# Two-layer trunk: gated convolution and spatial mixing, attention, squared-ReLU MLPs

A Trainium2 kernel in Tile, and a series of changes to it. Each change is traced through the code, then its result is given.

The kernel carries 256 tokens of width 2048 in `x_sb` through a convolution and spatial-gating mixer, a squared-ReLU MLP, causal attention and a second MLP. `load_chunk` brings weights in by DMA, and ScalarE and VectorE split them into `F32R` high and low parts; `unit` and `unit_t` accumulate three partial products over four chunks in PSUM. Activations are held transposed in pairs of tags "h" (four slots) and "a" (five slots), while PSUM tags "acc" and "tp" have four one-bank slots each. `norm_block` defers the transposes of a block by appending to `pending`, and the following unit runs them at its second chunk. Dependencies between engines and the reuse of slots are tracked from the tile accesses, so no semaphore is written by hand.

## The inputs

The reference program's inputs, by name, type and shape:

~~~text
x: float32 [1, 256, 2048]
mix_norm: float32 [2, 2048]
ffn_norm: float32 [2, 2048]
w_in: float32 [1, 2048, 5120]
conv_w: float32 [1, 1024, 3]
sgu_gain: float32 [1, 1024]
w_s: float32 [1, 8, 128, 128]
b_s: float32 [1, 8, 128]
w_mix_out: float32 [1, 2048, 2048]
w_qkv: float32 [1, 2048, 6144]
q_gain: float32 [1, 128]
k_gain: float32 [1, 128]
w_attn_out: float32 [1, 2048, 2048]
w_up: float32 [2, 2048, 8192]
w_down: float32 [2, 8192, 2048]
~~~

## The kernel

This version passes the check below.

~~~python
import math
from contextlib import ExitStack
import concourse.bass as bass
import concourse.tile as tile
from concourse import mybir
from concourse.masks import make_identity
from concourse._compat import with_exitstack
F32 = mybir.dt.float32
F32R = mybir.dt.float32r
I32 = mybir.dt.int32
AF = mybir.ActivationFunctionType
ALU = mybir.AluOpType
AX = mybir.AxisListType
P = 128
T = 256
NT = T // P
D = 2048
NB = 512
G = NB // P
NJ = D // NB
HEADS = 16
EPS = 1e-6
MASKED = -1e30
C_MIXG, C_FFNG, C_BS, C_CONV, C_QG, C_KG, C_END = 0, 32, 64, 72, 96, 97, 98
@with_exitstack
def trunk_kernel(ctx: ExitStack, tc, x, xT, vecs, sgu_gain, wsT, w_in, w_mix, w_qkv, w_ao, w_up, w_dn, out):
    nc = tc.nc
    pool = lambda name, bufs=1, **kw: ctx.enter_context(tc.tile_pool(name=name, bufs=bufs, **kw))
    const = pool("const")
    raws = pool("raws", 3)
    parts = pool("parts", 5)
    acts = pool("acts", 4)
    work = pool("work", 2)
    small = pool("small", 4)
    psum = pool("psum", 4, space=bass.MemoryType.PSUM)
    idle = lambda: None
    pending = []
    def load_chunk(src, first=False):
        raw = first_raw if first else raws.tile([P, G, NB], F32, name="raw")
        if not first:
            nc.sync.dma_start(raw, src)
        got = []
        for h in range(2):
            hi = parts.tile([P, 2, NB], F32R, name="whi")
            lo = parts.tile([P, 2, NB], F32R, name="wlo")
            for a, b in ((0, 1), (1, 2)) if first else ((0, 2),):
                w = raw[:, 2 * h + a:2 * h + b]
                nc.scalar.activation(hi[:, a:b], w, AF.Copy)
                nc.vector.tensor_tensor(lo[:, a:b], w, hi[:, a:b].bitcast(F32), ALU.subtract)
            got += [(hi[:, 0], lo[:, 0]), (hi[:, 1], lo[:, 1])]
        return got
    def unit(acts_t, src, order=(0, 1, 2, 3), first=False, last=False, behind=()):
        ps = [psum.tile([P, NB], F32, name=f"acc{t}", tag="acc") for t in range(NT)]
        for n, c in enumerate(order):
            if callable(acts_t[c]):
                acts_t[c] = acts_t[c]()
            chunk = load_chunk(src[c], first and n == 0)
            for later in behind[n:n + 1]:
                later()
            if n == 1 and pending:
                pending.pop()()
            ahi, alo = parts_of(acts_t[c])
            if last and n == G - 1:
                steps = [(k, t, term) for t in range(NT) for k in range(G) for term in range(3)]
            else:
                steps = [(k, t, term) for k in range(G) for term in range(3) for t in range(NT)]
            for k, t, term in steps:
                hi, lo = chunk[k]
                held, streamed = ((ahi, hi), (ahi, lo), (alo, hi))[term]
                start = n == 0 and k == 0 and term == 0
                stop = n == G - 1 and k == G - 1 and term == 2
                nc.tensor.matmul(ps[t], held[:, k, t * P:(t + 1) * P], streamed, start=start, stop=stop)
        return ps
    def unit_t(acts_t, src, behind=()):
        ps = [psum.tile([P, 2, T], F32, name=f"up{i}", tag="acc") for i in range(2)]
        for c in range(G):
            chunk = load_chunk(src[c])
            for later in behind[c:c + 1]:
                later()
            if c == 1 and pending:
                pending.pop()()
            xhi, xlo = parts_of(acts_t[c])
            for k, (hi, lo) in enumerate(chunk):
                for term in range(3):
                    held, streamed = ((hi, xhi), (hi, xlo), (lo, xhi))[term]
                    start = c == 0 and k == 0 and term == 0
                    stop = c == G - 1 and k == G - 1 and term == 2
                    for f in range(G):
                        nc.tensor.matmul(ps[f // 2][:, f % 2], held[:, f * P:(f + 1) * P], streamed[:, k],
                                         start=start and f % 2 == 0, stop=stop, skip_group_check=True)
        return ps
    def act_pair(tag):
        return acts.tile([P, G, 2, T], F32R, name=tag, tag=tag, bufs=4 if tag == "h" else 5)
    def parts_of(pair):
        return pair[:, :, 0], pair[:, :, 1]
    def split(pair, at, src):
        hi, lo = parts_of(pair)
        nc.scalar.activation(hi[at], src, AF.Copy)
        nc.vector.tensor_tensor(lo[at], src, hi[at].bitcast(F32), ALU.subtract)
    def split_scaled(pair, k, src, scale):
        hi, lo = parts_of(pair)
        nc.scalar.activation(hi[:, k], src, AF.Copy, scale=scale)
        nc.vector.scalar_tensor_tensor(lo[:, k], src, scale, hi[:, k].bitcast(F32), ALU.mult, ALU.subtract)
    def tps():
        return psum.tile([P, NB], F32, name="tp", tag="tp")
    def rsqrt_(v, n, name):
        y = small.tile([P, n], F32, name=name)
        a = small.tile([P, n], F32, name=name + "a")
        h = small.tile([P, n], I32, name=name + "i")
        nc.vector.tensor_scalar(h, v.bitcast(I32), 1, None, ALU.logical_shift_right)
        nc.vector.tensor_scalar(y.bitcast(I32), h, -1.0, float(0x5F3759DF), ALU.mult, ALU.add)
        nc.vector.tensor_scalar(v, v, -0.5, None, ALU.mult)
        for _ in range(3):
            nc.vector.tensor_tensor(a, y, y, ALU.mult)
            nc.vector.tensor_tensor(a, a, v, ALU.mult)
            nc.vector.scalar_tensor_tensor(y, a, 1.5, y, ALU.add, ALU.mult)
        return y
    first_raw = raws.tile([P, G, NB], F32, name="raw")
    vec = const.tile([P, C_END], F32, name="vec")
    warm = small.tile([P, 1], F32, name="warm")
    nc.vector.memset(warm, 0.0)
    nc.scalar.activation(warm, warm, AF.Copy)
    nc.scalar.dma_start(vec, vecs)
    ident = const.tile([P, P], F32, name="ident")
    make_identity(nc, ident)
    ones = const.tile([P, P], F32, name="ones")
    nc.vector.memset(ones, 1.0)
    x_sb = [const.tile([P, D], F32, name=f"x{t}") for t in range(NT)]
    wsT_sb = work.tile([P, 8, P], F32, name="wsT_sb", tag="B", bufs=1)
    sg = work.tile([P, 1024], F32, name="sg", tag="A", bufs=1)
    def load_x(j):
        for t in range(NT):
            cols = slice(j * NB, (j + 1) * NB)
            nc.sync.dma_start(x_sb[t][:, cols], x[t * P:(t + 1) * P, cols])
    def load_sgu():
        nc.sync.dma_start(wsT_sb, wsT)
        nc.sync.dma_start(sg, bass.AP(tensor=sgu_gain.tensor, offset=sgu_gain.offset, ap=[[0, P], [1, 1024]]))
        nc.gpsimd.affine_select(out=wsT_sb, in_=wsT_sb, pattern=[[0, 8], [1, P]], compare_op=ALU.is_ge,
                                fill=0.0, base=0, channel_multiplier=-1)
    def stats(ss, j):
        for t in range(NT):
            junk = work.tile([P, NB], F32, name="junk")
            xb = x_sb[t][:, j * NB:(j + 1) * NB]
            nc.vector.scalar_tensor_tensor(junk, xb, 1.0, xb, ALU.mult, ALU.mult, accum_out=ss[:, t, j:j + 1])
    def rstd_of(ss):
        v = small.tile([P, NT], F32, name="var")
        nc.vector.tensor_reduce(v, ss, AX.X, ALU.add)
        nc.vector.tensor_scalar(v, v, 1.0 / D, EPS, ALU.mult, ALU.add)
        return rsqrt_(v, NT, "rstd")
    def norm_block(hT, j, ss, gcol):
        stats(ss, j)
        pending.append(lambda: turn_block(hT, j, gcol))
    def turn_block(hT, j, gcol):
        pair = act_pair("h")
        for half in range(2):
            tp = tps()
            for i in range(2):
                for t in range(NT):
                    c = j * NB + (2 * half + i) * P
                    nc.tensor.transpose(tp[:, i * T + t * P:i * T + (t + 1) * P], x_sb[t][:, c:c + P], ident)
            for i in range(2):
                k = 2 * half + i
                g = gcol + j * G + k
                split_scaled(pair, k, tp[:, i * T:(i + 1) * T], vec[:, g:g + 1])
        hT[j] = pair
    def transposed(src):
        tiles = []
        for half in range(2):
            tp = tps()
            for i in range(2):
                for t in range(NT):
                    c = (2 * half + i) * P
                    nc.tensor.transpose(tp[:, i * T + t * P:i * T + (t + 1) * P], src[t][:, c:c + P], ident)
            tiles.append(tp)
        return tiles
    def split_transposed(src):
        pair = act_pair("a")
        for half, tp in enumerate(transposed(src)):
            split(pair, (slice(None), slice(2 * half, 2 * half + 2)), tp.rearrange("p (k t) -> p k t", k=2))
        return pair
    def scaled(ps, rstd, name, func=AF.Copy, bufs=2):
        got = []
        both = work.tile([P, NT, NB], F32, name=name, tag=name, bufs=bufs)
        for t in range(NT):
            s = both[:, t]
            nc.scalar.activation(s, ps[t], func, scale=rstd[:, t:t + 1])
            got.append(s)
        return got
    def new_ss():
        return small.tile([P, NT, NJ], F32, name="ss")
    def first_block(j):
        xt = acts.tile([P, G, T], F32, name="xt", tag="a", bufs=5)
        if j == 0:
            for k in range(G):
                nc.sync.dma_start(xt[:, k], xT[:, k])
                if k == 0:
                    nc.sync.dma_start(first_raw[:, 0], w_in[2][0][:, 0])
            for k in range(1, G):
                nc.sync.dma_start(first_raw[:, k], w_in[2][0][:, k])
        else:
            nc.sync.dma_start(xt, xT[:, j * G:(j + 1) * G])
        pair = act_pair("h")
        for k in range(G):
            g = C_MIXG + j * G + k
            split_scaled(pair, k, xt[:, k], vec[:, g:g + 1])
        return pair
    hT = [lambda j=j: first_block(j) for j in range(NJ)]
    mixed_in = [None] * 4
    tail = ()
    for half in range(2):
        ps_c = unit(hT, w_in[2 + half], first=half == 0, behind=tail)
        ps_x = unit(hT, w_in[4 + half], behind=[lambda j=j: load_x(j) for j in range(NJ)] if half == 0 else ())
        if half == 0:
            load_sgu()
            ss = new_ss()
            for j in range(NJ):
                stats(ss, j)
            rstd = rstd_of(ss)
        gc = scaled(ps_c, rstd, "gc")
        for t in range(NT):
            nc.vector.scalar_tensor_tensor(gc[t], ps_x[t], rstd[:, t:t + 1], gc[t], ALU.mult, ALU.mult)
        yp = work.tile([P, G, T + 2], F32, name="yp", tag="C", bufs=1)
        conv = work.tile([P, G, T], F32, name="conv", tag="E", bufs=1)
        nc.gpsimd.memset(yp[:, :, 0:2], 0.0)
        def convolve():
            for h2, tp in enumerate(transposed(gc)):
                nc.scalar.activation(yp[:, 2 * h2:2 * h2 + 2, 2:], tp.rearrange("p (k t) -> p k t", k=2), AF.Copy)
            for k in range(G):
                cw = C_CONV + 3 * (half * G + k)
                nc.vector.tensor_scalar(conv[:, k], yp[:, k, 0:T], vec[:, cw:cw + 1], None, ALU.mult)
                for tap in (1, 2):
                    nc.vector.scalar_tensor_tensor(conv[:, k], yp[:, k, tap:tap + T], vec[:, cw + tap:cw + tap + 1],
                                                   conv[:, k], ALU.mult, ALU.add)
        gb = scaled(unit(hT, w_in[half], behind=(idle, convolve)), rstd, "gc")
        def gate():
            for h2, tp in enumerate(transposed(gb)):
                at = conv[:, 2 * h2:2 * h2 + 2]
                nc.vector.tensor_tensor(at, tp.rearrange("p (k t) -> p k t", k=2), at, ALU.mult)
            mixed_in[half] = act_pair("a")
            split(mixed_in[half], (slice(None),), conv)
        v = scaled(unit(hT, w_in[8 + half], behind=(idle, gate)), rstd, "F", AF.Gelu_apprx_tanh, bufs=1)
        v2 = small.tile([P, NT, G], F32, name="v2")
        for t in range(NT):
            junk = work.tile([P, NB], F32, name="junk")
            nc.vector.tensor_tensor(junk, v[t], v[t], ALU.mult)
            nc.vector.tensor_reduce(v2[:, t], junk.rearrange("p (g d) -> p g d", g=G), AX.X, ALU.add)
        v2 = v2.rearrange("p t g -> p (t g)")
        nc.vector.tensor_scalar(v2, v2, 1.0 / P, EPS, ALU.mult, ALU.add)
        rv = rsqrt_(v2, NT * G, "rv")
        for t in range(NT):
            for k in range(G):
                g = half * G + k
                cols = slice(k * P, (k + 1) * P)
                nc.vector.scalar_tensor_tensor(v[t][:, cols], v[t][:, cols], rv[:, t * G + k:t * G + k + 1],
                                               sg[:, g * P:(g + 1) * P], ALU.mult, ALU.mult)
        mix = work.tile([P, NT, NB], F32, name="mix", bufs=1)
        def mix_tokens():
            for t in range(NT):
                m = tps()
                for k in range(G):
                    cols = slice(k * P, (k + 1) * P)
                    nc.tensor.matmul(m[:, cols], wsT_sb[:, half * G + k], v[t][:, cols], start=True, stop=True)
                for k in range(G):
                    b = C_BS + half * G + k
                    cols = slice(k * P, (k + 1) * P)
                    nc.vector.tensor_scalar(mix[:, t, cols], m[:, cols], vec[:, b:b + 1], None, ALU.add)
        u = scaled(unit(hT, w_in[6 + half], behind=(idle, idle, mix_tokens)), rstd, "gc", AF.Gelu_apprx_tanh)
        for t in range(NT):
            nc.vector.tensor_tensor(u[t], u[t], mix[:, t], ALU.mult)
        def turn(half=half, u=u):
            mixed_in[2 + half] = split_transposed(u)
        tail = (idle, turn)
    def project(acts_t, w, order, gcol, behind=()):
        ss = new_ss()
        hT = [None] * NJ
        for j in range(NJ):
            ps = unit(acts_t, w[j], order, behind=behind if j == 0 else ())
            for t in range(NT):
                xb = x_sb[t][:, j * NB:(j + 1) * NB]
                nc.vector.tensor_tensor(xb, ps[t], xb, ALU.add)
            norm_block(hT, j, ss, gcol)
        return hT, rstd_of(ss)
    def mlp(layer, hT, rstd, gcol):
        aT = {}
        rows = work.tile([P, T], F32, name="rows", tag="C", bufs=1)
        def spread():
            tp = tps()
            for t in range(NT):
                held = work.tile([P, P], F32, name="held", tag="qT")
                nc.vector.tensor_scalar(held, ones, rstd[:, t:t + 1], None, ALU.mult)
                nc.tensor.matmul(tp[:, t * P:(t + 1) * P], held, ident, start=True, stop=True)
            nc.scalar.activation(rows, tp[:, :T], AF.Copy)
        def up(j):
            pair = act_pair("a")
            got = unit_t(hT, w_up[layer, j], (idle, idle, spread) if j == 0 else ())
            for half in range(2):
                r = work.tile([P, 2, T], F32, name="r")
                nc.vector.scalar_tensor_tensor(r, got[half], 0.0, rows.unsqueeze(1).broadcast_to([P, 2, T]),
                                               ALU.max, ALU.mult)
                nc.scalar.activation(r, r, AF.Square)
                split(pair, (slice(None), slice(2 * half, 2 * half + 2)), r)
            aT[j] = pair
        ss = new_ss()
        nxt = [None] * NJ
        done = 0
        for s in range(4):
            while done < min(16, 4 * s + 5):
                up(done)
                done += 1
            for j in range(NJ):
                last = s == 3 and j == NJ - 1 and gcol is None
                ps = unit([aT[4 * s + c] for c in range(4)], w_dn[layer, s, j], last=last)
                for t in range(NT):
                    w = NB // 2 if last and t == NT - 1 else NB
                    for a in range(0, NB, w):
                        cols = slice(j * NB + a, j * NB + a + w)
                        xb = x_sb[t][:, cols]
                        nc.vector.tensor_tensor(xb, ps[t][:, a:a + w], xb, ALU.add)
                        if s == 3 and gcol is None:
                            nc.sync.dma_start(out[t * P:(t + 1) * P, cols], xb)
                if s == 3 and gcol is not None:
                    norm_block(nxt, j, ss, gcol)
        return (nxt, rstd_of(ss)) if gcol is not None else None
    hT, rstd = project(mixed_in, w_mix, (0, 2, 1, 3), C_FFNG, tail)
    hT, rstd = mlp(0, hT, rstd, C_MIXG + 16)
    scale = P ** -0.5
    SEG = ((0, P), (P, P + T))
    dist = const.tile([P, P + T], F32, name="dist")
    for t, (a, b) in enumerate(SEG):
        nc.gpsimd.iota(dist[:, a:b], pattern=[[1, b - a]], base=-t * P, channel_multiplier=-1,
                       allow_small_or_imprecise_dtypes=True)
        nc.gpsimd.affine_select(out=dist[:, a:b], in_=dist[:, a:b], pattern=[[-1, b - a]], compare_op=ALU.is_ge,
                                fill=MASKED, base=t * P, channel_multiplier=1)
    def head_norm(ps, rstd, gain, tag):
        q = scaled(ps, rstd, "gc")
        q2 = small.tile([P, NT, G], F32, name="v2")
        for t in range(NT):
            junk = work.tile([P, NB], F32, name="junk")
            nc.vector.tensor_tensor(junk, q[t], q[t], ALU.mult)
            nc.vector.tensor_reduce(q2[:, t], junk.rearrange("p (g d) -> p g d", g=G), AX.X, ALU.add)
        q2 = q2.rearrange("p t g -> p (t g)")
        nc.vector.tensor_scalar(q2, q2, 1.0 / P, EPS, ALU.mult, ALU.add)
        rq = rsqrt_(q2, NT * G, "rv")
        for t in range(NT):
            for k in range(G):
                cols = slice(k * P, (k + 1) * P)
                nc.vector.tensor_scalar(q[t][:, cols], q[t][:, cols], rq[:, t * G + k:t * G + k + 1], None, ALU.mult)
        def flip():
            qT = work.tile([P, G, T], F32, name="qT", tag=tag, bufs=1)
            for half, tp in enumerate(transposed(q)):
                nc.scalar.activation(qT[:, 2 * half:2 * half + 2], tp.rearrange("p (k t) -> p k t", k=2), AF.Copy,
                                     scale=gain)
            return qT
        return flip
    def scores(hg, qT, kT):
        s = work.tile([P, G, P + T], F32, name="s", tag="A", bufs=1)
        mx = small.tile([P, NT, G], F32, name="mx")
        sm = small.tile([P, NT, G], F32, name="sm")
        for k in range(G):
            slope = 2.0 ** (-8.0 * (hg * G + k + 1) / HEADS)
            tp = tps()
            for t, (a, b) in enumerate(SEG):
                nc.tensor.matmul(tp[:, a:b], qT[:, k, t * P:(t + 1) * P], kT[:, k, 0:b - a], start=True, stop=True)
            nc.vector.scalar_tensor_tensor(s[:, k], dist, slope / scale, tp[:, :P + T], ALU.mult, ALU.add)
        for t, (a, b) in enumerate(SEG):
            nc.vector.tensor_reduce(mx[:, t], s[:, :, a:b], AX.X, ALU.max)
        nc.vector.tensor_scalar(mx, mx, -scale, None, ALU.mult)
        for k in range(G):
            for t, (a, b) in enumerate(SEG):
                nc.scalar.activation(s[:, k, a:b], s[:, k, a:b], AF.Exp, bias=mx[:, t, k:k + 1], scale=scale,
                                     accum_out=sm[:, t, k:k + 1])
        nc.vector.reciprocal(sm, sm)
        for k in range(G):
            for t, (a, b) in enumerate(SEG):
                nc.vector.tensor_scalar(s[:, k, a:b], s[:, k, a:b], sm[:, t, k:k + 1], None, ALU.mult)
        return s
    def attend(s, v):
        def turn(k):
            tp = tps()
            for n, a in enumerate((0, P, 2 * P)):
                nc.tensor.transpose(tp[:, n * P:(n + 1) * P], s[:, k, a:a + P], ident)
            pT = work.tile([P, T + P], F32, name="pT")
            nc.scalar.activation(pT, tp[:, :T + P], AF.Copy)
            return pT
        pair = act_pair("a")
        pTs = [turn(0), turn(1)]
        for half in range(2):
            po = tps()
            for i in range(2):
                k = 2 * half + i
                pT = pTs[k]
                cols = slice(k * P, (k + 1) * P)
                nc.tensor.matmul(po[:, i * T:(i + 1) * T], v[0][:, cols], pT[:, 0:T], start=True, stop=False)
                nc.tensor.matmul(po[:, i * T + P:(i + 1) * T], v[1][:, cols], pT[:, T:T + P], start=False, stop=True)
                if half == 0:
                    pTs.append(turn(k + 2))
            split(pair, (slice(None), slice(2 * half, 2 * half + 2)), po.rearrange("p (k t) -> p k t", k=2))
        return pair
    oT = [None] * 4
    tail = [idle] * G
    for hg in range(4):
        got = {}
        def flip_q():
            got["qT"] = flip()
        def flip_k():
            got["kT"] = flip()
        def softmax():
            got["s"] = scores(hg, got["qT"], got["kT"])
        flip = head_norm(unit(hT, w_qkv[hg], behind=tail), rstd, vec[:, C_QG:C_QG + 1], "B")
        flip = head_norm(unit(hT, w_qkv[4 + hg], behind=(idle, idle, flip_q)), rstd, vec[:, C_KG:C_KG + 1], "C")
        v = scaled(unit(hT, w_qkv[8 + hg], behind=(idle, idle, flip_k, softmax)), rstd, "E", bufs=1)
        def put(hg=hg, got=got, v=v):
            oT[hg] = attend(got["s"], v)
        tail = (idle, put)
    hT, rstd = project(oT, w_ao, (0, 1, 2, 3), C_FFNG + 16, tail)
    mlp(1, hT, rstd, None)
def kernel(**inputs):
    import numpy as np
    import concourse.bacc as bacc
    from concourse.bass_utils import run_bass_kernel_spmd as run
    a = {k: np.asarray(v) for k, v in inputs.items()}
    def blocks(w):
        k, n = w.shape
        w = w.reshape(k // D, 4, G, P, n // NB, NB).transpose(0, 4, 1, 3, 2, 5)
        return np.ascontiguousarray(w)
    x = a["x"].reshape(T, D)
    rows = lambda v, n: v.reshape(n, P).T
    vecs = np.concatenate([
        rows(a["mix_norm"], 32), rows(a["ffn_norm"], 32), a["b_s"][0].T,
        a["conv_w"][0].reshape(8, P, 3).transpose(1, 0, 2).reshape(P, 24),
        rows(a["q_gain"], 1), rows(a["k_gain"], 1)], axis=1)
    laid = {
        "x": x,
        "xT": x.T.reshape(D // P, P, T).transpose(1, 0, 2),
        "vecs": vecs,
        "sgu_gain": a["sgu_gain"],
        "wsT": a["w_s"][0].transpose(2, 0, 1),
        "w_in": blocks(a["w_in"][0])[0],
        "w_mix": blocks(a["w_mix_out"][0])[0],
        "w_qkv": blocks(a["w_qkv"][0])[0],
        "w_ao": blocks(a["w_attn_out"][0])[0],
        "w_up": np.stack([blocks(w)[0] for w in a["w_up"]]),
        "w_dn": np.stack([blocks(w) for w in a["w_down"]]),
    }
    nc = bacc.Bacc("TRN2", target_bir_lowering=False, num_devices=1)
    arrays, args = {}, []
    for name, v in laid.items():
        v = np.ascontiguousarray(v)
        arrays[f"in_{name}"] = v
        args.append(nc.dram_tensor(f"in_{name}", v.shape, mybir.dt.from_np(v.dtype), kind="ExternalInput").ap())
    args.append(nc.dram_tensor("out_dram", (T, D), F32, kind="ExternalOutput").ap())
    with tile.TileContext(nc) as tc:
        trunk_kernel(tc, *args)
    r = run(nc, [arrays], core_ids=[0])
    return r.results[0]["out_dram"].reshape(1, T, D)
~~~

## The check

Each version is built for the chip and then run in the instruction-level simulator with its race detector on. The run must end, and the outputs must be finite and agree with the reference within bounds. A version can fail by a data race (a PSUM bank conflict among them), a semaphore race, a deadlock, NaN or inf, wrong values, a read of memory that it has not written, or a refusal by the build. The simulator fills memory that was never written with NaN and refuses most reads of bytes that still belong to an earlier tile. Tile gives a tile its slot at its first write; tiles of one tag take their slots in the order in which the code first writes them, while other ready work may be reordered; a deadlock over slots is found when the kernel is built.

## Change 1, to the kernel above

~~~diff
--- before.py
+++ after.py
@@ -71,23 +71,21 @@
                 stop = n == G - 1 and k == G - 1 and term == 2
                 nc.tensor.matmul(ps[t], held[:, k, t * P:(t + 1) * P], streamed, start=start, stop=stop)
         return ps
-    def unit_t(acts_t, src, behind=()):
-        ps = [psum.tile([P, 2, T], F32, name=f"up{i}", tag="acc") for i in range(2)]
+    def unit_t(acts_t, src):
+        ps = [psum.tile([P, 2, T], F32, name=f"up{f}", tag="acc" if f < 2 else "tp") for f in range(G)]
         for c in range(G):
             chunk = load_chunk(src[c])
-            for later in behind[c:c + 1]:
-                later()
             if c == 1 and pending:
                 pending.pop()()
-            xhi, xlo = parts_of(acts_t[c])
+            both = acts_t[c]
             for k, (hi, lo) in enumerate(chunk):
-                for term in range(3):
-                    held, streamed = ((hi, xhi), (hi, xlo), (lo, xhi))[term]
-                    start = c == 0 and k == 0 and term == 0
-                    stop = c == G - 1 and k == G - 1 and term == 2
-                    for f in range(G):
-                        nc.tensor.matmul(ps[f // 2][:, f % 2], held[:, f * P:(f + 1) * P], streamed[:, k],
-                                         start=start and f % 2 == 0, stop=stop, skip_group_check=True)
+                start, stop = c == 0 and k == 0, c == G - 1 and k == G - 1
+                for f in range(G):
+                    nc.tensor.matmul(ps[f], hi[:, f * P:(f + 1) * P], both[:, k], start=start, stop=False,
+                                     skip_group_check=True)
+                for f in range(G):
+                    nc.tensor.matmul(ps[f][:, 0], lo[:, f * P:(f + 1) * P], both[:, k, 0], start=False, stop=stop,
+                                     skip_group_check=True)
         return ps
     def act_pair(tag):
         return acts.tile([P, G, 2, T], F32R, name=tag, tag=tag, bufs=4 if tag == "h" else 5)
@@ -123,8 +121,6 @@
     nc.scalar.dma_start(vec, vecs)
     ident = const.tile([P, P], F32, name="ident")
     make_identity(nc, ident)
-    ones = const.tile([P, P], F32, name="ones")
-    nc.vector.memset(ones, 1.0)
     x_sb = [const.tile([P, D], F32, name=f"x{t}") for t in range(NT)]
     wsT_sb = work.tile([P, 8, P], F32, name="wsT_sb", tag="B", bufs=1)
     sg = work.tile([P, 1024], F32, name="sg", tag="A", bufs=1)
@@ -282,22 +278,18 @@
         return hT, rstd_of(ss)
     def mlp(layer, hT, rstd, gcol):
         aT = {}
-        rows = work.tile([P, T], F32, name="rows", tag="C", bufs=1)
-        def spread():
-            tp = tps()
-            for t in range(NT):
-                held = work.tile([P, P], F32, name="held", tag="qT")
-                nc.vector.tensor_scalar(held, ones, rstd[:, t:t + 1], None, ALU.mult)
-                nc.tensor.matmul(tp[:, t * P:(t + 1) * P], held, ident, start=True, stop=True)
-            nc.scalar.activation(rows, tp[:, :T], AF.Copy)
+        rstd2 = small.tile([P, NT], F32, name="rstd2")
+        nc.vector.tensor_tensor(rstd2, rstd, rstd, ALU.mult)
         def up(j):
             pair = act_pair("a")
-            got = unit_t(hT, w_up[layer, j], (idle, idle, spread) if j == 0 else ())
+            got = unit_t(hT, w_up[layer, j])
             for half in range(2):
                 r = work.tile([P, 2, T], F32, name="r")
-                nc.vector.scalar_tensor_tensor(r, got[half], 0.0, rows.unsqueeze(1).broadcast_to([P, 2, T]),
-                                               ALU.max, ALU.mult)
-                nc.scalar.activation(r, r, AF.Square)
+                for f in range(2):
+                    ps = got[2 * half + f]
+                    nc.scalar.activation(r[:, f], ps[:, 1], AF.Copy)
+                    nc.vector.tensor_tensor(r[:, f], ps[:, 0], r[:, f], ALU.add)
+                nc.vector.scalar_tensor_tensor(r, r, 0.0, r, ALU.max, ALU.mult)
                 split(pair, (slice(None), slice(2 * half, 2 * half + 2)), r)
             aT[j] = pair
         ss = new_ss()
@@ -315,7 +307,7 @@
                     for a in range(0, NB, w):
                         cols = slice(j * NB + a, j * NB + a + w)
                         xb = x_sb[t][:, cols]
-                        nc.vector.tensor_tensor(xb, ps[t][:, a:a + w], xb, ALU.add)
+                        nc.vector.scalar_tensor_tensor(xb, ps[t][:, a:a + w], rstd2[:, t:t + 1], xb, ALU.mult, ALU.add)
                         if s == 3 and gcol is None:
                             nc.sync.dma_start(out[t * P:(t + 1) * P, cols], xb)
                 if s == 3 and gcol is not None:
~~~

The change gives each `unit_t` block four PSUM tiles, streams both halves of an activation pair in one matmul, and moves the `rstd` scaling from `up` to the down projection's residual add as `rstd2`. Two things are to be checked: whether the "tp" slots serve both `unit_t` and the `turn_block` popped at `c == 1`, and whether `rstd2` scales each token's contribution exactly as squared `rows` did.

`psum` gives each tag four one-bank slots. `unit_t` first writes `up0` and `up1` in "acc" and `up2` and `up3` in "tp" at `c == 0`. The `turn_block` popped at `c == 1` calls `tps()` twice, so "tp" needs at most 2 + 2 = 4 slots. Only `up(0)` of each `mlp` meets that pop. Earlier "tp" tiles have their readers earlier in the code, none waiting for this unit, so their slots come free.

Each `ps[f]` starts its own bank over 512 columns, `lo` adds to `ps[f][:, 0]`, and `up` sums both halves, so the three products remain. That add takes one PSUM operand, the limit that the Trainium skill's "PSUM — Partial Sum Buffer" sets for VectorE.

`r` becomes relu(z)·z = relu(z)². Formerly column t of `rows` held token t's rstd, and the square gave rstd²·relu(z)². The down matmul sums over features, so a token's factor passes through it. Row p of `ps[t]` is token 128t + p, and `rstd2[:, t:t + 1]` multiplies that row for every `s` before the add to `xb`.

Verdict: it passes the check.

Result: the version passed the check.

## Change 2, on top of change 1

~~~diff
--- before.py
+++ after.py
@@ -137,7 +137,7 @@
         for t in range(NT):
             junk = work.tile([P, NB], F32, name="junk")
             xb = x_sb[t][:, j * NB:(j + 1) * NB]
-            nc.vector.scalar_tensor_tensor(junk, xb, 1.0, xb, ALU.mult, ALU.mult, accum_out=ss[:, t, j:j + 1])
+            nc.scalar.activation(junk, xb, AF.Square, accum_out=ss[:, t, j:j + 1])
     def rstd_of(ss):
         v = small.tile([P, NT], F32, name="var")
         nc.vector.tensor_reduce(v, ss, AX.X, ALU.add)
@@ -202,6 +202,7 @@
         return pair
     hT = [lambda j=j: first_block(j) for j in range(NJ)]
     mixed_in = [None] * 4
+    sums_in = {}
     tail = ()
     for half in range(2):
         ps_c = unit(hT, w_in[2 + half], first=half == 0, behind=tail)
~~~

The change computes the row sums of squares in `stats` with a ScalarE `AF.Square` activation and its `accum_out`, and adds an empty dictionary `sums_in`. Two things are to be checked: whether `accum_out` leaves exactly the block's sum in `ss[:, t, j:j + 1]` without depending on earlier contents, and whether the activation reads `xb` only after its load or residual add has written it.

`ss` comes from `new_ss()` with no memset, and `stats` names `ss[:, t, j:j + 1]` only as an output. ScalarE's accumulator output is the fp32 sum of the results along the free dimension, here 512 squares. `scores` uses the same form: `sm` is never cleared, `AF.Exp` writes it through `accum_out`, and `reciprocal` reads it, so the output replaces what the column held. Two values of `t` and four of `j` write all eight columns before `tensor_reduce(v, ss, AX.X, ALU.add)` reads them.

`xb` is first written by the DMAs of `load_x`, which the code places inside the `ps_x` unit, above the `stats` loop. In `project` and `mlp` the VectorE residual add precedes `norm_block`. The activation names the same `x_sb` columns, so the tracked read-after-write gives ScalarE a wait on that writer. The next residual add into those columns waits for this read in turn. `junk` has no reader here, so its slot is released after the activation. Every edge points backward in the code, so no circle forms; `sums_in` is an unused dictionary.

Verdict: it passes the check.

Result: the version passed the check.

## Change 3, on top of change 1

~~~diff
--- before.py
+++ after.py
@@ -28,11 +28,15 @@
     pool = lambda name, bufs=1, **kw: ctx.enter_context(tc.tile_pool(name=name, bufs=bufs, **kw))
     const = pool("const")
     raws = pool("raws", 3)
-    parts = pool("parts", 5)
+    parts = pool("parts", 6)
     acts = pool("acts", 4)
-    work = pool("work", 2)
     small = pool("small", 4)
     psum = pool("psum", 4, space=bass.MemoryType.PSUM)
+    scope = ctx.enter_context(ExitStack())
+    def stage(name):
+        scope.close()
+        return scope.enter_context(tc.tile_pool(name=name, bufs=2))
+    work = stage("mix0")
     idle = lambda: None
     pending = []
     def load_chunk(src, first=False):
~~~

The change raises `parts` from five buffers to six and opens `work` through `stage`, on a nested `ExitStack` called `scope`, after the other pools. Two things are to be checked: whether `scope` keeps the `work` pool open until its last tile is used and closes it in stack order, and whether all SBUF pools, with the larger `parts`, fit the usable bytes of a partition.

`scope` is the last entry on `ctx`, and `stage` is called once, with "mix0". Its `scope.close()` finds an empty stack, and the pool opened after it stays open until `ctx` unwinds, after the last `mlp`. `scope` then closes before `psum`, `small` and the others, so stack order holds.

Per partition, `const` holds 18,848 bytes: 416 for `vec`, 512 for `ident`, 16,384 for `x_sb` and 1,536 for `dist`. `raws` takes 3 × 8,192 = 24,576, `acts` nine slots of 8,192 = 73,728, and `small` 13 tags of four 32-byte slots = 1,664. `parts` now takes 6 × 2 × 4,096 = 49,152. The sum is 167,968. The Trainium skill's "SBUF — State Buffer" gives about 208 KiB usable, 212,992 bytes, so about 45,000 remain.

`work` comes last. It needs 8,192 for `gc`, 6,144 for "A", 4,128 for "C", 3,072 for `pT`, and 4,096 each for "B", "E", "F", `mix`, `junk` and `r`: 46,112. That is over 1,000 bytes too many, so the build cannot place "mix0".

Verdict: the build refuses it.

Result: the version was refused by the build.

~~~text
ValueError: Not enough space for pool "mix0" with 45.03125 kb per partition, max_allocated=0 in MemoryType.SB. There was 43.8125 kb per partition left
  Pool allocated at kernel.py:38
  line 449, in kernel: trunk_kernel(tc, *args)
~~~
